# A change to a kernel

A Trainium2 kernel in raw Bass. Each change is traced through the code before it is run; then its result is given, and at the end why.

## The inputs

From the reference program:

~~~python
D_MODEL = 2048
BATCH = 1
SEQ = 256
DEPTH = 2
SSM_WIDTH = D_MODEL // 2
SSM_GROUP = 16
SSM_GROUPS = SSM_WIDTH // SSM_GROUP
SSM_STATE = 64
ATTN_WIDTH = D_MODEL - SSM_WIDTH
HEAD_DIM = 64
ATTN_HEADS = ATTN_WIDTH // (2 * HEAD_DIM)
MIX_WIDTH = SSM_WIDTH + ATTN_WIDTH
IN_WIDTH = 2 * SSM_WIDTH + 4 * ATTN_WIDTH
ROPE_THETA = 10000.0
Q_BLOCK = 128
NORM_EPS = 1e-6
DT_MIN = 1e-3
DT_MAX = 1e-1
DEPTH_2 = 1
CHUNK = 64
PLE_DIM = 256
RW_HEADS = 16
RW_HEAD_DIM = 64
RW_WIDTH = RW_HEADS * RW_HEAD_DIM
RW_DECAY_LORA = 64
RW_A_LORA = 64
RW_GATE_LORA = 160
RW_GN_EPS = 64e-5
RW_COLS = 3 * RW_WIDTH + RW_DECAY_LORA + RW_A_LORA + RW_GATE_LORA
RW_SPLITS = (RW_WIDTH, 2 * RW_WIDTH, 3 * RW_WIDTH, 3 * RW_WIDTH + RW_DECAY_LORA, 3 * RW_WIDTH + RW_DECAY_LORA + RW_A_LORA)
MLA_HEADS = 8
MLA_Q_RANK = 512
MLA_KV_RANK = 512
MLA_NOPE = 128
MLA_ROPE = 64
MLA_V = 128
MLA_COLS = MLA_Q_RANK + MLA_KV_RANK + MLA_ROPE
ROPE_BASE = 10000.0
GATE_COLS = 2 * D_MODEL
D_FF = 5632
def setup_inputs(seed=0):
    out = dict(first_inputs(seed))
    for name, value in second_inputs(seed + 1).items():
        if name != "x":
            out[name + "_2"] = value
    return out
def setup_inputs(seed=0):
    import zlib
    import numpy as np
    out = dict(_drawn_inputs(seed))
    spreads = {}
    factors = {'norm_g': 6.398,
     'ssm_a_re': 64.0,
     'ssm_a_im': 58.544,
     'ssm_b_re': 64.0,
     'ssm_b_im': 64.0,
     'ssm_c_re': 64.0,
     'ssm_c_im': 64.0,
     'ssm_log_step': 64.0,
     'b_glu': 8.0,
     'lam_q1': 3.916,
     'lam_k1': 8.0,
     'lam_q2': 8.0,
     'sub_g': 8.0,
     'rw_w2_2': 28.853,
     'rw_lnx_w_2': 32.752,
     'rw_lnx_b_2': 34.368,
     'mla_q_norm_2': 8.0,
     'mla_kv_norm_2': 8.0,
     'post_mix_norm_2': 3.713,
     'pre_ffn_norm_2': 3.775,
     'conv_b_2': 3.839,
     'post_ffn_norm_2': 18.195,
     'ple_norm_2': 23.62,
     'rw_k_k_2': 3.755,
     'rw_k_a_2': 2.902,
     'rw_r_k_2': 2.995}
    for name, (base, spread) in spreads.items():
        noise = np.random.default_rng([zlib.crc32(name.encode()), seed]).standard_normal(out[name].shape)
        drawn = base * np.exp(spread * noise) if base else spread * noise
        out[name] = __import__('jax').numpy.asarray(drawn.astype(out[name].dtype))
    for name, factor in factors.items():
        out[name] = (out[name] * factor).astype(out[name].dtype)
    return out
~~~

## The kernel

This version passes the check below. Parts that the changes do not touch are left out, as marked.

~~~python
import math
from contextlib import ExitStack
import numpy as np
import concourse.bass as bass
from concourse import mybir
F32 = mybir.dt.float32
FR = mybir.dt.float32r
I32 = mybir.dt.int32
ALU = mybir.AluOpType
ACT = mybir.ActivationFunctionType
AX = mybir.AxisListType.X
MUL, ADD, SUB, MAX, MIN = ALU.mult, ALU.add, ALU.subtract, ALU.max, ALU.min
# ... lines 13 to 20 left out
for _n, _c in PARAMS:
# ... lines 22 to 29 left out
CCOL = {}
NCON = 0
for _n, _c in CONSTS:
    CCOL[_n] = NCON
# ... lines 34 to 76 left out
    put("quad", np.broadcast_to(p[:, None] % 32 == 0, (128, 3)))
    put("nsgn", np.where(top, -1, 1))
    put("cm", np.broadcast_to(np.arange(32) > 0, (128, 32)))
    return c
NR = 3
# ... lines 82 to 88 stand in the diff
    def __init__(self, at):
        self.at = at
    def alloc(self, n):
        assert not self.at < N1 < self.at + n
        self.at += n
        assert self.at <= N1 + N2, self.at
        return self.at - n
_c = Cursor(0)
RING = _c.alloc(NR * UNIT)
X = _c.alloc(4096)
PAR = _c.alloc(NPAR)
CON = _c.alloc(NCON)
COS = _c.alloc(256)
SIN = _c.alloc(256)
MODC = _c.alloc(96)
GP = _c.alloc(16)
RS = _c.alloc(256)
RS2 = _c.alloc(256)
LAM = _c.alloc(4)
CA = _c.alloc(16)
# ... lines 109 to 117 stand in the diff
WI2 = _c.alloc(512)
APR = _c.alloc(768)
APT, ASM, ANM, ASS, AMH = ACC + 512, ACC + 896, ACC + 904, ACC + 912, ACC + 916
# ... lines 121 to 128 stand in the diff
_c = Cursor(BASE)
AR, BK, Y, G = (_c.alloc(n) for n in (4096, 4096, 2048, 2048))
KPE, KPZ, LO, GD, GD2 = (_c.alloc(256) for _ in range(5))
PL, OMM, OKA, W0H = (_c.alloc(n) for n in (64, 27, 8, 16))
TMPS = _c.at
DD, OO, MRB, DT, MRK, EE, D2, D2T = (_c.alloc(512) for _ in range(8))
Q0T, QTT, BTM = (_c.alloc(n) for n in (768, 768, 1024))
BT, KTT, KE, VTK = (_c.alloc(256) for _ in range(4))
_c = Cursor(TMPS)
LD, CU, AA, KK, RT1, RT2, LW = (_c.alloc(n) for n in (256, 256, 256, 256, 256, 256, 384))
ST_ = DD
QN, QP, KN, VV2 = AR, AR + 2048, BK, BK + 2048
CQ = TMPS + 1536
MPR, MPT, MSM, MNM = TMPS + 1024, TMPS + 1408, TMPS + 1792, TMPS + 1800
GT = TMPS
MO = BK
_c = Cursor(BASE)
FO, FT, EM, PP = (_c.alloc(n) for n in (4096, 1536, 4096, 512))
# ... lines 147 to 149 left out
class Mem:
    def __init__(self, nc, ctx):
        self.ar = ctx.enter_context(nc.sbuf_tensor("arena", [128, N1], F32))
        self.fr = ctx.enter_context(nc.sbuf_tensor("rounded", [128, NF], FR))
        with nc.sbuf_tensor("upper", [128, N2], F32) as up:
# ... lines 155 to 157 left out
        self.scr_u = nc.dram_tensor("scr_u", (2, 1024, 256), F32).ap()
        self.scr_y = nc.dram_tensor("scr_y", (2, 1024, 256), F32).ap()
# ... lines 160 to 171 left out
    def V(self, off, *dims, p0=0, np_=128):
        t, n, o = (self.ar, N1, off) if off < N1 else (self.up, N2, off - N1)
        return bass.AP(tensor=t, offset=p0 * n + o, ap=[[n, np_]] + self.steps(dims))
    def R(self, off, *dims, np_=128):
        t, n, o = (self.fr, NF, off) if off < NF else (self.upr, N2, off - NF)
        return bass.AP(tensor=t, offset=o, ap=[[n, np_]] + self.steps(dims))
    def B(self, bank, off, *dims, p0=0, np_=128):
        return bass.AP(tensor=self.ps, offset=p0 * 4096 + bank * 512 + off, ap=[[4096, np_]] + self.steps(dims))
    def par(self, name, j=0, np_=128, p0=0):
        return self.V(PAR + PCOL[name] + j, 1, np_=np_, p0=p0)
    def con(self, name, n=None, j=0, np_=128, p0=0):
        return self.V(CON + CCOL[name] + j, n or dict(CONSTS)[name], np_=np_, p0=p0)
# ... lines 184 to 225 left out
        self.o, self.name, self.l, self.n, self.bank, self.before = o, name, l, n, bank, before
        self.kind = "xf" if (name, l) == ("w_outm", 1) else kind_of(name, n)
        self.slots = {}
class Timeline:
# ... lines 230 to 234 left out
        self.bgs = []
# ... lines 236 to 238 left out
        self.marks = set()
# ... lines 240 to 260 left out
    def add(self, *beat):
        self.beats.append(beat)
# ... lines 263 to 301 left out
        before, self.bank_user[b] = self.bank_user.get(b), user
# ... lines 303 to 317 left out
    def drain(self, *gens):
        while any(g in self.bgs for g in gens):
            self.bg()
# ... lines 321 to 344 left out
    def stream(self, name, l, u0, n0, nt, nk, per=8, late=None):
        held = []
        for blk in range(nt * nk):
            at = blk
            if (name, u0) in PAIRS and 8 <= blk < 24:
                at = blk + 8 if blk < 16 else blk - 8
# ... lines 351 to 382 left out
    def modulation(self, l, cols, banks):
        for n, j in enumerate(cols):
            b = banks[n % len(banks)]
            for q in range(4):
                while self.paced and len(self.order) == self.raw_at:
                    yield "wait"
# ... lines 389 to 397 left out
                if q == 2 and n and len(banks) > 1:
                    self.add("modend", l, cols[n - 1], banks[(n - 1) % 2])
                    self.marks.add(("mod", l, cols[n - 1]))
                yield "unit"
            if len(banks) == 1 or j == cols[-1]:
                self.add("modend", l, j, b)
# ... lines 404 to 420 stand in the diff
            if b % 2 and b < 15:
                both.append(self.s5_phases(l, b // 2 + 1))
            while both:
                for g in list(both):
# ... lines 425 to 441 stand in the diff
        self.add("s5_phase", l, p)
        for _ in range(4):
            yield
        self.add("s5_sine", l, p)
        yield
    def load_u8(self, l):
        for half in range(2):
            while ("w_in", l, 3 + 4 * half) not in self.marks:
                yield
            for _ in range(3 + 4 * half):
# ... lines 452 to 510 left out
    def run(self):
# ... lines 512 to 515 left out
        g5 = self.s5(0)
# ... lines 517 to 522 left out
        parts = 0
        for n, _ in enumerate(first):
# ... lines 525 to 541 left out
        gm = g_mod()
        self.paced = True
        for l in range(2):
            if l:
                self.paced = False
                self.drain(gm)
                self.banks = [0, 1, 2, 7]
                self.rms(("x", 0), ("w_outm", 0, 15))
                self.ready("w_in", 48)
                self.add("recip", ("x", 0))
                for i in range(4):
                    self.add("gp", 1, i)
# ... lines 554 to 560 stand in the diff
            ga = self.attention(l)
            self.bgs.append(ga)
            self.mod_rest = 8
            self.stream("w_in", l, 48 * l + 8, 8, 40, 16, per=2)
            while l == 0 and ("mod", 0, 11) not in self.marks:
# ... lines 566 to 577 stand in the diff
            if l:
                self.add("pos2")
            self.stream("w_outm", l, 8 * l, 0, 16, 8, per=4)
        self.ready("w_in2", 0)
        gf = self.final()
        def late():
            self.add("rms2")
            self.add("rw_zero")
            self.bgs.append(gf)
        self.stream("w_in2", 0, 0, 0, 28, 16, late=late)
        self.drain(gf)
# ... lines 589 to 593 left out
        self.drain(gr)
# ... lines 595 to 604 left out
        gm = self.mla()
        self.bgs.append(gm)
        self.stream("w_brw", 0, 0, 0, 16, 8, per=1)
        self.drain(gm)
# ... lines 609 to 665 left out
    def then_inc(self, sem, *keys):
        p = self.port
        p.signals.count(sem, 1, p.name, *keys)
        p.n[sem] = p.n.get(sem, 0) + 1
        p.newest, self.told = (sem, p.n[sem]), True
        if self.ins is not None:
            self.ins.then_inc(p.signals.sems[sem], 1)
class Port:
# ... lines 674 to 677 left out
    def wait_ge(self, sem, key):
        if self.e is not None:
            self.wait_value(sem, self.signals.value[sem, key])
# ... lines 681 to 684 left out
    def begin(self):
# ... lines 686 to 693 left out
    def dma(self, out, in_, sem, key):
        self.signals.count(sem, 16, self.name, key)
        if self.e is not None:
            self.e.dma_start(out, in_).then_inc(self.signals.sems[sem], 16)
    def tt(self, o, a, b, op):
        self.begin()
        return self.put(self.e and self.e.tensor_tensor(o, a, b, op))
    def ts(self, o, a, s1, s2, o1, o2=None):
        self.begin()
        if s2 is None:
            return self.put(self.e and self.e.tensor_scalar(o, a, s1, None, o1))
        return self.put(self.e and self.e.tensor_scalar(o, a, s1, s2, o1, o2))
    def stt(self, o, a, s, b, o1, o2):
        self.begin()
        return self.put(self.e and self.e.scalar_tensor_tensor(out=o, in0=a, scalar=s, in1=b, op0=o1, op1=o2))
# ... lines 709 to 723 left out
    def act(self, o, a, f, bias=None, scale=1.0, accum=None):
        self.begin()
        kw = {} if accum is None else {"accum_out": accum}
        if f != ACT.Copy:
            kw["bias"] = self.m.con("zero", np_=o.ap[0][1], p0=o.offset // o.ap[0][0]) if bias is None else bias
        return self.put(self.e and self.e.activation(o, a, f, scale=scale, **kw))
# ... lines 730 to 767 left out
def parted(m, tag, j):
# ... lines 769 to 778 left out
    src, to = (UT, U8) if tag[0] == "ys" else (QT, KT)
    return (m.up_tile(to, j), m.up_tile(src, j)), src + 256 * j, (tag[0], tag[1], j)
U4 = [(hd, hf) for hd in range(2) for hf in range(2)]
def tensor_program(pe, m, tl, D):
    V, R, B, con = m.V, m.R, m.B, m.con
# ... lines 784 to 842 left out
        for i, at in enumerate((RS, RS2)):
# ... lines 844 to 849 left out
    def s5_prep(l, b, i):
# ... lines 851 to 897 left out
    def att(l, h, i):
# ... lines 899 to 930 left out
    def rw(i, s, slot):
        Rf, Kf, Vf = AR + 512 * i + 256, BK + 512 * i + 256, Y + 256 * i
        Af, Bf = AR + 512 * i, BK + 512 * i
        def half(base, hd, hf, *dims):
# ... lines 935 to 1049 left out
    def rw_post(i, s):
# ... lines 1051 to 1056 left out
        if s < 2:
            src = Y + 512 * i if s == 0 else MRB
# ... lines 1059 to 1097 left out
    play = dict(mm=mm, ev=ev, mod=mod, modend=modend, sq=sq, rms=rms, rms2=rms2, rmsf=rmsf, lam=lam, s5_prep=s5_prep, s5_run=s5_run, att=att,
# ... lines 1099 to 1107 left out
def scalar_program(act, m, tl, D):
    V, R, B, con, par = m.V, m.R, m.B, m.con, m.par
    def begin():
# ... lines 1111 to 1116 left out
        act.act(V(BASE, 16), V(PAR + PCOL["c"], 16), ACT.Tanh, bias=V(LAM, 1), scale=0.5).then_inc("mod_act", "silu")
        act.wait_ge("l_con", 0)
        act.wait_ge("l_par", 0)
    def hi(p):
        u, src = half_at(tl, p)
        act.wait_ge(f"ring{tl.place[u]}", u)
        if p >= NS:
            act.wait_ge("mm", ("half", p - NS))
        act.act(R(p % NS * 2 * HALF, HALF), V(src, HALF), ACT.Copy).then_inc("w_hi", p)
# ... lines 1126 to 1132 left out
    def sq(tag, k):
        act.wait_ge("l_x", 0)
        act.act(V(UT + 256 * k, 256), V(X + 256 * k, 256), ACT.Square).then_inc("norm_act", ("sq", tag, k))
    def rms(tag, total):
        act.wait_ge("norm_pe", tag)
        act.act(V(RS, 256), B(3, 0, 256), ACT.Sqrt, bias=con("eps"), scale=1.0 / 2048).then_inc("norm_act", ("sqrt", tag))
    def rms2():
        act.wait_ge("norm_pe", "h2")
        act.act(V(RSH, 256), B(3, 0, 256), ACT.Sqrt, bias=V(LAM, 1), scale=1.0 / 2048)
        act.act(V(RS, 256), B(3, 256, 256), ACT.Sqrt, bias=con("eps"), scale=1.0 / 2048).then_inc("norm_act", ("sqrt", "h2"))
    def h(l, k):
# ... lines 1144 to 1147 left out
        act.act(hi, V(UT + 256 * k, 256), ACT.Identity, bias=V(MODC + 48 * l + k, 1)).then_inc("h_act", (l, k))
    def hf(k):
        act.wait_ge("x_dve", ("mo", k // 4))
        act.wait_ge("mm", ("out", tl.out_of["w_out2", 0, 15].o))
        act.act(m.HT(k)[0], V(X + 256 * k, 256), ACT.Copy, scale=par("pre_ffn", k)).then_inc("h_act", ("f", k))
    def sqf(g):
        act.act(V(AR + 1024 * g, 1024), V(X + 1024 * g, 1024), ACT.Square).then_inc("norm_act", ("sqf", g))
    def rmsf():
        act.wait_ge("norm_pe", "hf")
        act.act(V(RS, 256), B(3, 0, 256), ACT.Sqrt, bias=con("eps"), scale=1.0 / 2048).then_inc("norm_act", ("sqrt", "hf"))
# ... lines 1158 to 1171 left out
    def part(tag, j):
        to, src, key = parted(m, tag, j)
# ... lines 1174 to 1183 left out
        elif tag == "p":
            act.wait_ge("l_p", 0)
        elif tag[0] == "ys":
            act.wait_ge("s5_dve", ("out", tag[1], j))
# ... lines 1188 to 1194 stand in the diff
        if i == 2:
            act.wait_ge("s5_dve", ("arg", l))
            act.act(V(PK, 576), V(PK, 576), ACT.Exp).then_inc("s5_act", ("pk", l))
            act.act(V(EM1, 64), V(RE, 64), ACT.Tanh, scale=0.5).then_inc("s5_act", ("tanh", l))
        if i in (4, 5):
            act.wait_ge("s5_dve", ("p", l, i - 4))
            at = (P1, P2)[i - 4]
            act.act(V(at, 576), V(at, 576), ACT.Sin).then_inc("s5_act", ("p", l, i - 4))
        if i == 6:
            for j, at in enumerate((CO, SI, T2)):
                act.wait_ge("s5_dve", ("trig", l, j))
                act.act(V(at, 64), V(at, 64), ACT.Sin).then_inc("s5_act", ("trig", l, j))
    def s5_prep(l, b, i):
        CC, VX, WI, CT, NST, ST, D0 = SETS[b % 2]
        if i == 5:
            act.wait_ge("s5_pe", ("vx", l, b))
            act.act(V(VX, 512), B(4, 0, 512), ACT.Copy).then_inc("s5_act", ("vx", l, b))
        if i == 7:
# ... lines 1213 to 1215 left out
            act.act(V(KS + 112, (240, 4), (1, 128), np_=16), B(4, 0, 4, 128, np_=16), ACT.Copy).then_inc("s5_act", ("ks", l, b))
    def s5_sine(l, p):
        both = lambda at: V(at, (CT1 - ARE, 2), (1, 128))
        act.wait_ge("s5_dve", ("ph", l, p))
        act.act(both(ARE), both(ARE), ACT.Sin, bias=con("hpi"), scale=-1.0)
        act.act(both(ARE + 128), both(ARE + 256), ACT.Sin, scale=con("nsgn"))
        act.act(both(ARE + 256), both(ARE + 256), ACT.Sin, scale=con("sgn")).then_inc("s5_act", ("ph", l, p))
    def s5_run(l, b, i):
        for at, pe_key, to, src, key in ((1, "x", XT, 0, "xt"), (5, "y", YT, 128, "yt"), (7, "yu", U8 + 128 * b, 0, "y")):
# ... lines 1225 to 1235 stand in the diff
            for mp in range(2):
                for qb in range(2):
                    n = 2 * mp + qb
                    p = V(APR + 384 * mp + 128 * qb, 128 * (qb + 1))
# ... lines 1240 to 1259 left out
    def rw_first():
        act.wait_ge("ev_dve", ("ev", tl.out_of["w_in2", 0, 26].o))
        act.act(V(LO, 256, np_=64), V(LO, 256, np_=64), ACT.Tanh)
        act.act(V(GD, 256), V(GD, 256), ACT.Tanh, scale=0.5)
        act.act(V(GD2, 256, np_=32), V(GD2, 256, np_=32), ACT.Tanh, scale=0.5).then_inc("rw_act", "lora")
    def rw(i, s, slot):
        if s == 1:
            act.wait_ge("rw_pe", ("d", i))
            act.act(V(LD, 256), B(3, 0, 256), ACT.Tanh, bias=V(W0H + i, 1), scale=0.5)
            act.act(V(AA, 256), B(4, 0, 256), ACT.Tanh, bias=V(W0H + 8 + i, 1), scale=0.5).then_inc("rw_act", ("ld", i))
# ... lines 1270 to 1295 left out
        if s == 8:
            act.wait_ge("rw_pe", ("s5", i))
# ... lines 1298 to 1307 left out
    def rw_post(i, s):
        if s == 2:
            act.wait_ge("rw_pe", ("var", i))
            act.act(V(DT, 512), B(4, 0, 512), ACT.Sqrt, bias=con("gneps"), scale=1.0 / 64).then_inc("rw_act", ("std", i))
# ... lines 1312 to 1331 left out
    def ev(t, ph):
# ... lines 1333 to 1375 left out
        elif t.kind == "xf" and ph == 1:
# ... lines 1377 to 1379 left out
            act.act(V(tile_ready(act, t.slots[1]), 256), x, ACT.Square, scale=par("final_g", n)).then_inc("sq_act", key)
# ... lines 1381 to 1400 left out
        elif t.kind in ("up0", "up1"):
            j, part = n // 2, n % 2
            if ph == 1:
                act.wait_ge("ev_rs", key)
                if j:
                    act.wait_ge("f_dve", ("gf"[part], j - 1))
                act.act(V(FT + 256 * part, 256), V(TMP + 256 * t.slots[0][0], 256), ACT.Identity, bias=par("conv_b", j + 44 * part),
                        scale=V(PAR + PCOL["conv_w"] + j + 44 * part + 176, 1)).then_inc("ev_act", key)
            if part == 0 and ph == 2:
                act.wait_ge("f_dve", ("q", j))
                act.act(V(FT + 512, 256), V(FT + 512, 256), ACT.Tanh).then_inc("f_act", ("t", j))
# ... lines 1412 to 1420 left out
        elif t.kind == "d1" and ph == 1:
            square(t, FO + 256 * n, "ev_dve")
            act.act(V(FO + 256 * n, 256), V(FO + 256 * n, 256), ACT.Copy, scale=par("post_ffn", n)).then_inc("g_act", key)
        elif t.kind == "pg" and ph == 2:
            square(t, EM + 256 * n, "em_dve")
            act.act(V(EM + 256 * n, 256), V(EM + 256 * n, 256), ACT.Copy, scale=par("ple_norm", n)).then_inc("g_act", key)
    play = dict(begin=begin, hi=hi, modrow=modrow, sq=sq, rms=rms, rms2=rms2, rmsf=rmsf, h=h, hf=hf, sqf=sqf, xs=xs, lam=lam, tables=tables, part=part,
                s5_setup=s5_setup, s5_prep=s5_prep, s5_sine=s5_sine, s5_run=s5_run, s5_out=s5_out, att=att, rw_first=rw_first, rw=rw,
                rw_post=rw_post, cq=cq, mla=mla, ev=ev)
    for beat, *of in tl.beats:
        if beat in play:
            play[beat](*of)
    act.begin()
def rw_place(n):
    return (AR + 512 * n + 256 if n < 8 else BK + 512 * (n - 8) + 256 if n < 16 else Y + 256 * (n - 16) if n < 24
            else (LO, GD, GD2)[n - 24])
# ... lines 1437 to 1459 stand in the diff
        dve.tt(lo, src, hi.bitcast(F32), SUB).then_inc("rhs", key)
    def begin():
        dve.memset(V(LAM, 1), 0.0).then_inc("mod_dve", "zero")
        dve.wait_ge("mod_act", "silu")
        dve.ts(V(BASE, 16), V(BASE, 16), 0.5, 0.5, MUL, ADD)
# ... lines 1465 to 1467 left out
    def lo(p):
        u, src = half_at(tl, p)
        dve.wait_ge("w_hi", p)
        off = p % NS * 2 * HALF
        dve.tt(R(off + HALF, HALF), V(src, HALF), R(off, HALF).bitcast(F32), SUB).then_inc("w_lo", p)
# ... lines 1473 to 1479 left out
    def rms2():
        dve.wait_ge("sum_pool", ("ev", tl.out_of["w_outm", 1, 15].o))
        dve.stt(V(RS, 256), V(RS2, 256), 1e-6, V(RS, 256), MUL, ADD).then_inc("norm_dve", "mixed")
# ... lines 1483 to 1487 left out
        dve.tt(V(QT, 2, np_=64), V(PAR + PCOL["lam"], 2, np_=64), V(PAR + PCOL["lam"] + 2, 2, np_=64), MUL)
# ... lines 1489 to 1496 left out
    def tables(which, i):
# ... lines 1498 to 1503 left out
        sin_arg(V(COS, 256), V(t + 256, 256), V(t + 512, 256), 0.25, con("hpi")).then_inc("table_dve", (which, 0))
        sin_arg(V(SIN, 256), V(t + 256, 256), V(t + 512, 256), 0.0, con("zero")).then_inc("table_dve", (which, 1))
# ... lines 1506 to 1508 left out
    def h(l, k):
# ... lines 1510 to 1512 left out
        for j in ([k] if k % 4 == 0 and l == 0 or k == 0 else []) + ([k + 1] if k < last else []):
            dve.stt(V(UT + 256 * j, 256), V(X + 256 * j, 256), V(GP + j, 1), V(RS, 256), MUL, MUL).then_inc("h_dve", (l, j))
        dve.wait_ge("h_act", (l, k))
        dve.stt(lo, t, V(MODC + 48 * l + k, 1), hi.bitcast(F32), ADD, SUB).then_inc("rhs", ("h", l, k))
    def hf(k):
        hi, lo = m.HT(k)
        dve.wait_ge("h_act", ("f", k))
        dve.stt(lo, V(X + 256 * k, 256), par("pre_ffn", k), hi.bitcast(F32), MUL, SUB).then_inc("rhs", ("hf", k))
    def xs(g):
        hi, lo = m.HT4(g)
        dve.wait_ge("part_act", ("xs", g))
        dve.tt(lo, V(X + 1024 * g, 1024), hi.bitcast(F32), SUB).then_inc("rhs", ("xs", g))
    def fin(k):
        x = V(X + 256 * k, 256)
        dve.stt(x, x, V(PAR + PCOL["final_g"] + k, 1), V(RS, 256), MUL, MUL).then_inc("x_dve", ("fin", k))
# ... lines 1528 to 1560 stand in the diff
            dve.stt(V(CO, 64), V(T2, 64), -2.0, V(CO, 64), MUL, ADD)
            dve.stt(V(SI, 64), V(EM1, 64), 1.0, V(SI, 64), ADD, MUL)
            dve.tt(V(T1, 64), V(ARE, 64), V(ARE, 64), MUL)
# ... lines 1564 to 1569 stand in the diff
            dve.tt(V(QR, 64), V(QR, 64), V(T1, 64), MUL)
            dve.tt(V(QI, 64), V(SI, 64), V(ARE, 64), MUL)
# ... lines 1572 to 1583 stand in the diff
        CC, VX, WI, CT, NST, ST, D0 = SETS[b % 2]
        g0 = 4 * b
        BC = BC0 + 256 * (b % 2)
        def pw(base, n):
# ... lines 1588 to 1590 left out
        if i == 0:
            dve.wait_ge(f"l_bc{b % 2}", (l, b))
            dve.ts(V(BC + 128, 128), V(BC + 128, 128), con("sgn"), None, MUL)
# ... lines 1594 to 1598 left out
        if i == 2:
            dve.tt(V(VV, 512), V(VV, 512), V(TM, 512), ADD).then_inc("s5_dve", ("vv", l, b))
# ... lines 1601 to 1603 left out
        if i == 3:
            dve.tt(V(TM, 4, 9, 16), pw(P2, 9), ch(BC + 192, 9), MUL)
            dve.tt(V(CC, 576), V(CC, 576), V(TM, 576), ADD).then_inc("s5_dve", ("cc", l, b))
    def s5_phase(l, p):
        gap, first = CT1 - ARE, 8 * p + 4
        both = lambda at: V(at, (gap, 2), (1, 128))
        turns = lambda a: V(a + first, (-4, 2), (1, 4), (0, 32))
# ... lines 1611 to 1615 left out
        dve.stt(both(ARE), both(ARE + 256), -1.0, both(ARE + 256), MUL, MAX).then_inc("s5_dve", ("ph", l, p))
    def s5_run(l, b, i):
        CC, VX, WI, CT, NST, ST, D0 = SETS[b % 2]
        if i == 3:
            two = lambda a: V(a, (0, 2), (1, 128))
            dve.wait_ge("s5_pe", ("xs", l, b))
            dve.wait_ge("s5_act", ("ph", l, b // 2))
            dve.tt(V(ZZ, 2, 128), B(3, 256, 2, 128), two(CT), MUL)
            dve.tt(V(ZY, 2, 128), B(3, 256, 2, 128), V(NST, 2, 128), MUL)
            dve.tt(V(ZZ, 2, 128), V(ZZ, 2, 128), V(ZY + 128, (-128, 2), (1, 128)), ADD)
            for at in (0, 128):
                dve.scan(V(ZY + at, 128), V(D0, 128), V(ZZ + at, 128))
            dve.tt(V(ZZ, 2, 128), V(ZY, 2, 128), V(CT, (ST - CT, 2), (1, 128)), MUL)
            if b:
# ... lines 1630 to 1650 stand in the diff
                dve.wait_ge("att_pe", ("s", l, h, mp))
            dve.tt(V(APR, (384, 2), (256, 2), (1, 128)), B(5, 0, (512, 2), (256, 2), (1, 128)),
                   V(CON + CCOL["caus"], (0, 2), (0, 2), (1, 128)), ADD)
            dve.copy(V(APR + 128, (384, 2), (1, 128)), B(5, 128, (512, 2), (1, 128)))
        if i == 2:
            for qb in range(2):
                dve.red(V(ANM + qb, (2, 2)), V(APR + 128 * qb, (384, 2), (1, 128 * (qb + 1))), MAX)
            dve.ts(V(ANM + 4, 4), V(ANM, 4), -64 ** -0.5, None, MUL).then_inc("att_dve", ("nm", l, h))
        if i == 4:
            dve.wait_ge("att_act", ("p", l, h))
            dve.recip(V(ASM + 4, 4), V(ASM, 4))
            dve.ts(V(ASM + 6, 2), V(ASM + 6, 2), V(LAM + l, 1), None, MUL).then_inc("att_dve", ("r", l, h))
        if i == 6:
            dve.wait_ge("att_act", ("w", l, h))
            dve.stt(V(APR, 128), V(APR, 128), V(ASM + 4, 1), V(APR + 384, 128), MUL, SUB)
            dve.stt(V(APR + 128, 256), V(APR + 128, 256), V(ASM + 5, 1), V(APR + 512, 256), MUL,
                    SUB).then_inc("att_dve", ("w", l, h))
        if i == 14:
            dve.wait_ge("att_pe", ("yt", l, h))
            dve.wait_ge("l_z", ("att", l, h))
            dve.stt(V(QT + 256 * h, 256), B(6, 0, 256), V(LAM + 2 + l, 1), V(GB, 256), MUL, MUL).then_inc("att_dve", ("y", l, h))
    def glu_first(l):
# ... lines 1673 to 1675 left out
        dve.ts(V(GP, 8), V(PAR + PCOL["b_glu"] + l * 16 + 8, 8), 0.5, None, MUL).then_inc("glu_dve", ("gp", l))
# ... lines 1677 to 1681 left out
        dve.memset(V(KPZ, 256, np_=64), 0.0).then_inc("rw_dve", "init")
    def rw_first():
        dve.wait_ge("rw_act", "lora")
        dve.ts(V(GD, 256), V(GD, 256), 0.5, 0.5, MUL, ADD)
        dve.ts(V(GD2, 256, np_=32), V(GD2, 256, np_=32), 0.5, 0.5, MUL, ADD).then_inc("rw_dve", "gd")
    def rw(i, s, slot):
# ... lines 1688 to 1699 left out
        if s == 2:
# ... lines 1701 to 1704 left out
            dve.stt(V(RT2, 256), V(Rf, 256), par("r_k", i), V(Kf, 256), MUL, MUL).then_inc("rw_dve", ("rk", i))
# ... lines 1706 to 1712 left out
        if s == 3:
            dve.tt(V(LD, 256), V(CU, 256), V(LD, 256), SUB).then_inc("rw_dve", ("ld2", i))
# ... lines 1715 to 1788 left out
    def cq(g):
# ... lines 1790 to 1792 left out
        for k in range(4):
            src = V(CQ + 1024 * g + 256 * k, 256)
# ... lines 1795 to 1812 left out
    def post(tag, g):
        src, stream, sem = {"mo": (MO, "w_out2", "ev_act"), "fo": (FO, "w_down1", "g_act"), "em": (EM, "w_pg", "g_act")}[tag]
# ... lines 1815 to 1823 left out
    def ev(t, ph):
# ... lines 1825 to 1827 left out
        if t.kind in ("rw", "kpe", "cq", "gate", "up0", "up1") and ph == 0:
            np_ = 32 if t.kind == "rw" and n == 26 else 128
            at = tile_ready(dve, t.slots[0])
# ... lines 1831 to 1864 left out
        elif t.kind in ("xa", "xo", "xf"):
# ... lines 1866 to 1871 left out
            if ph == 2 and t.kind == "xf":
                hi, lo = m.HT(n)
                dve.wait_ge("h_act", (2, n))
                dve.stt(lo, x, V(GPM + n, 1), hi.bitcast(F32), MUL, SUB).then_inc("rhs", ("h", 2, n))
        elif t.kind == "rw" and ph == 2:
# ... lines 1877 to 1879 left out
            dve.stt(o, V(TMP + 256 * t.slots[0][0], 255, np_=np_), par("mu", n, np_=np_), o, MUL, ADD).then_inc("ev_dve", key)
        elif t.kind == "cq" and ph == 2:
            add_square(t, (n - 28) % 4 == 0, (RS, RS2)[(n - 28) // 4])
        elif t.kind in ("brw", "bmla"):
            g = n if t.kind == "brw" else 16 + n
            gt, mx = V(GT + 256 * (g % 4), 256), V(mix_tile(n), 256)
            if ph == 0:
                dve.wait_ge("mm", ("out", t.o))
                dve.wait_ge(f"l_gt{g % 4}", g)
                if t.kind == "brw":
                    dve.stt(mx, gt, 1.0, pv, ADD, MUL).then_inc("ev_dve", key)
                else:
                    dve.stt(gt, gt, 1.0, pv, ADD, MUL).then_inc("ev_dve", key)
# ... lines 1893 to 1897 left out
        elif t.kind in ("up0", "up1") and ph == 2:
            j, part = n // 2, n % 2
            w, o = PAR + PCOL["conv_w"] + j + 44 * part, FT + 256 * part
            dve.wait_ge("ev_act", key)
            at = TMP + 256 * t.slots[0][0]
            dve.stt(V(o + 1, 255), V(at, 255), V(w + 88, 1), V(o + 1, 255), MUL, ADD)
            dve.stt(V(o + 2, 254), V(at, 254), V(w, 1), V(o + 2, 254), MUL, ADD).then_inc("ev_dve", key)
# ... lines 1905 to 1909 left out
            else:
                f = V(FT + 768 + 256 * (j % 2), 256)
                dve.stt(f, V(FT + 512, 256), 0.5, V(o, 256), MUL, MUL).then_inc("f_dve", ("f", j))
        elif t.kind == "up0" and ph == 3:
            q = V(FT + 512, 256)
            dve.wait_ge("f_act", ("t", n // 2))
            dve.stt(q, q, 1.0, V(FT, 256), ADD, MUL).then_inc("f_dve", ("g", n // 2))
        elif t.kind == "up1" and ph == 4:
# ... lines 1918 to 1920 left out
            dve.tt(lo, V(FT + 768 + 256 * (j % 2), 256), hi.bitcast(F32), SUB).then_inc("rhs", ("ft", j))
# ... lines 1922 to 1929 left out
        elif t.kind == "pg":
            x = V(EM + 256 * n, 256)
            if ph == 1:
                dve.wait_ge("ev_act", key)
                dve.stt(x, s, 1.0, x, ADD, MUL).then_inc("em_dve", key)
            if ph == 3:
                add_square(t, n == 0, RS2)
    play = dict(begin=begin, lo=lo, modend=modend, recip=recip, rms2=rms2, lam=lam, tables=tables, gp=gp, h=h, hf=hf, xs=xs, fin=fin, part=part,
                s5_setup=s5_setup, s5_prep=s5_prep, s5_phase=s5_phase, s5_run=s5_run, s5_out=s5_out, att=att, glu_first=glu_first,
                rw_zero=rw_zero, rw_first=rw_first, rw=rw, rw_seq=rw_seq, rw_post=rw_post, cq=cq, mla=mla, post=post, ev=ev)
    for beat, *of in tl.beats:
        if beat in play:
            play[beat](*of)
    dve.begin()
def gpsimd_program(pool, m, tl, D):
    V = m.V
    def pos2():
        pool.wait_ge("mm", ("out", tl.out_of["w_glu", 1, 15].o))
        pool.dma(V(G, 256).bitcast(I32), D["pos2"], "l_pos", 2)
    def begin():
# ... lines 1950 to 1956 stand in the diff
            pool.dma(V(ARE, 192), D["ssm_a"][l], "l_s5", l)
    def bc(l, b):
        pool.dma(V(BC0 + 256 * (b % 2), 256), D["ssm_bc"][l * 16 + b], f"l_bc{b % 2}", (l, b))
    def s5_first(l):
        if l:
            pool.wait_ge("s5_dve", ("set", l))
        for b in range(2):
            bc(l, b)
    def s5_prep(l, b, i):
        WI = SETS[b % 2][2]
        if i == 3 and b < 14:
            pool.wait_ge("s5_dve", ("cc", l, b))
            bc(l, b + 2)
        if i == 7:
            pool.wait_ge("s5_act", ("ks", l, b))
            if b >= 2:
# ... lines 1973 to 1986 stand in the diff
            pool.wait_ge(f"sl{t.slots[0][0]}", ("ev", t.o))
            if h:
                pool.wait_ge("att_dve", ("y", l, h - 1))
            elif l:
                pool.wait_ge("glu_dve", ("y", 0, 7))
            pool.dma(V(GB, 256), m.scr_z[l, 8 + h], "l_z", ("att", l, h))
        if i == 11:
            pool.wait_ge("att_act", ("ss", l, h))
            pool.ts(V(ASS, 2), V(ASS, 2), 1e-6, None, ADD).then_inc("att_pool", ("sum", l, h))
            pool.wait_ge("att_pool", ("sum", l, h))
            pool.tt(V(ASS + 2, 2), V(ASS, 2), V(AMH, 2), ALU.pow).then_inc("att_pool", ("rs", l, h))
    def rw_first():
# ... lines 1999 to 2008 left out
    def extras(i):
        b, g = (DD, OO) if i % 2 == 0 else (MRK, EE)
        for place, at, sem in ((b, 40, f"l_bo{i % 2}"), (g, 32, f"l_gg{i % 2}")):
            for n in range(2):
                pool.wait_ge(*spilled[at + 2 * i + n])
            pool.dma(V(place, 2, 256), m.scr_g[at + 2 * i:at + 2 * i + 2].rearrange("n p t -> p n t"), sem, i)
# ... lines 2015 to 2081 left out
        elif t.kind == "brw":
            gate(n)
        elif t.kind == "bmla" and ph == 0:
            gate(16 + n)
# ... lines 2086 to 2092 stand in the diff
            play[beat](*of)
def sync_program(sp, m, tl, D, out):
    V = m.V
    def fetch(u):
# ... lines 2097 to 2100 left out
        elif v >= 0:
            p = next(p for p, x in enumerate(tl.part) if x == (v, 1))
            sp.wait_ge("w_lo", p)
        sp.dma(V(ring_at(tl, u), UNIT), D["w_down" if name[:6] == "w_down" else name][i], f"ring{tl.place[u]}", u)
    def s5_u8(l, half):
        for j in range(4 * half, 4 * half + 4):
            sp.wait_ge(f"u{j}", l)
        for q in range(8):
            src = bass.AP(tensor=m.scr_u.tensor, offset=m.scr_u.offset + l * 262144 + half * 131072 + (7 - q) * 32,
# ... lines 2110 to 2115 left out
    play = dict(fetch=fetch, s5_u8=s5_u8, post=post)
# ... lines 2117 to 2120 left out
def build_program(nc, D, out):
# ... lines 2122 to 2124 left out
    with ExitStack() as ctx:
# ... lines 2126 to 2136 left out
        with nc.Block() as block:
            @block.sync
            def _(e):
                sync_program(port("sp", e), m, tl, D, out)
            @block.tensor
            def _(e):
                tensor_program(port("pe", e), m, tl, D)
            @block.scalar
            def _(e):
                scalar_program(port("act", e), m, tl, D)
            @block.vector
            def _(e):
                vector_program(port("dve", e), m, tl, D)
            @block.gpsimd
            def _(e):
# ... lines 2152 to 2164 left out
def arrange(i):
# ... lines 2166 to 2174 left out
    src = {
# ... lines 2176 to 2239 left out
~~~

## The check

Each version is built for the chip and then run in the instruction-level simulator with its race detector on. The run must end, and the outputs must be finite and agree with the reference within bounds. A version can fail by a data race, a semaphore race, a deadlock, NaN or inf, wrong values, a read of memory that it has not written, or a refusal by the build. The simulator fills memory that was never written with NaN and refuses most reads of bytes that still belong to an earlier tile.

## Change 1, to the kernel above

~~~diff
--- before.py
+++ after.py
@@ -82,7 +82,7 @@
 UNIT = 2048
 NS = 4
 HALF = 1024
-N1, N2 = 25348, 11264
+N1, N2 = 25348, 11392
 NF = NS * 2 * HALF + 2 * 4096
 HS = NS * 2 * HALF
 class Cursor:
@@ -109,9 +109,9 @@
 TMP = _c.alloc(1024)
 BASE = _c.at
 ACC = _c.alloc(1024)
-IM, QR, QI, R8, ARE, AIM, STP, RE, TH, T1, T2, CO, SI, EM1 = (_c.alloc(64) for _ in range(14))
+IM, R8, ARE, AIM, STP, RE, TH, T1, T2, CO, SI, EM1 = (_c.alloc(64) for _ in range(12))
 P1, P2, PK = (_c.alloc(576) for _ in range(3))
-BC0, BB = _c.alloc(512), _c.alloc(128)
+BC0, GS = _c.alloc(512), _c.alloc(256)
 CC1, VV, VX1, WI1, TM, KS = (_c.alloc(n) for n in (576, 512, 512, 512, 576, 960))
 CT1 = _c.alloc(512)
 ZZ, ZY = _c.alloc(256), _c.alloc(256)
@@ -121,8 +121,9 @@
 _c = Cursor(N1)
 UT, U8, QT, KT, VT_ = (_c.alloc(2048) for _ in range(5))
 GB, FREE = _c.alloc(512), _c.alloc(512)
+QR, QI = _c.alloc(64), _c.alloc(64)
 KB, VB, PQ = VT_, VT_ + 512, VT_ + 1024
-XT, YT, SN = BB, SI, QR
+XT, YT, SN = CON + CCOL["spare"], SI, QR
 GPM = CA
 RSH = CON + CCOL["spare"]
 SETS = ((CC1, VX1, WI1, CT1, CT1 + 128, CT1 + 256, CT1 + 384), (PK, FREE, WI2, ARE, ARE + 128, ARE + 256, ARE + 384))
@@ -404,17 +405,21 @@
                 self.marks.add(("mod", l, j))
                 yield "end"
     def s5(self, l):
-        for i in range(8):
-            self.add("s5_setup", l, i)
-            yield
-            if l:
-                yield
+        for i, parts in enumerate((1, 2, 1, 4, 3, 2, 1, 5)):
+            for part in range(parts):
+                self.add("s5_setup", l, i, part)
+                if l or part == parts - 1:
+                    yield
+                if l:
+                    yield
         self.add("s5_first", l)
         for x in self.s5_prepare(l, 0):
             yield
         for x in self.s5_phases(l, 0):
             yield
         while ("u8", l, 0) not in self.marks:
+            yield
+        for _ in range(6):
             yield
         for b in range(16):
             both = [self.s5_follow(l, b)] + ([self.s5_prepare(l, b + 1)] if b < 15 else [])
@@ -425,17 +430,27 @@
                     if next(g, self) is self:
                         both.remove(g)
                 yield
-        self.add("s5_y", l)
-        for _ in range(20):
-            yield
-        for j in range(9):
-            self.add("s5_out", l, j)
-            yield
-            yield
-            if j:
-                self.add("part", ("ys", l), j - 1)
-            yield
-            yield
+            self.marks.add(("s5", l, b))
+    def s5_back(self, l):
+        for half in range(2):
+            while ("s5", l, 8 * half + 7) not in self.marks:
+                yield
+            self.add("s5_y", l, half)
+            for _ in range(14):
+                yield
+            self.add("s5_yr", l, half)
+            for _ in range(8):
+                yield
+            for j in range(4 * half, 4 * half + 4):
+                self.add("s5_out", l, j, 0)
+                for _ in range(3):
+                    yield
+                self.add("s5_out", l, j, 1)
+                for _ in range(2):
+                    yield
+                self.add("part", ("ys", l), j)
+                for _ in range(3):
+                    yield
     def s5_phases(self, l, p):
         for _ in range(10 if p else 0):
             yield
@@ -554,7 +569,8 @@
                 for k in range(16):
                     self.add("h", l, k)
             else:
-                self.bgs += [g5, gm]
+                gy = self.s5_back(0)
+                self.bgs += [g5, gy, gm]
             self.bgs.append(self.load_u8(l))
             self.mod_rest = 4
             self.stream("w_in", l, 48 * l, 0, 8, 16, per=4)
@@ -566,12 +582,12 @@
                 self.bg()
             self.drain(ga)
             self.stream("w_outa", l, 8 * l, 0, 16, 8, per=2)
-            self.drain(g5)
+            self.drain(g5, gy)
             self.add("glu_first", l)
             self.mod_rest = 2
             if l == 0:
-                g5 = self.s5(1)
-                self.bgs.append(g5)
+                g5, gy = self.s5(1), self.s5_back(1)
+                self.bgs += [g5, gy]
             self.mod_rest = 4
             self.stream("w_glu", l, 8 * l, 0, 16, 8, per=4)
             self.mod_rest = 4
@@ -1188,7 +1204,9 @@
         elif tag[0] == "att":
             act.wait_ge("att_dve", ("y", tag[1], j))
         act.act(to[0], V(src, 256), ACT.Copy).then_inc("part_act", key)
-    def s5_setup(l, i):
+    def s5_setup(l, i, part):
+        if part:
+            return
         if i == 0:
             act.wait_ge("l_s5", l)
             act.act(V(STP, 64), V(STP, 64), ACT.Exp).then_inc("s5_act", ("step", l))
@@ -1225,11 +1243,10 @@
             if i == at:
                 act.wait_ge("s5_pe", (pe_key, l, b))
                 act.act(V(to, 128), B(3, src, 128), ACT.Copy).then_inc("s5_act", (key, l, b))
-    def s5_out(l, j):
-        if j < 8:
-            s = TM + 256 * (j % 2)
+    def s5_out(l, j, part):
+        if part == 0:
             act.wait_ge("s5_dve", ("gelu", l, j))
-            act.act(V(s, 256), V(s, 256), ACT.Tanh).then_inc("s5_act", ("gelu", l, j))
+            act.act(V(GS, 256), V(GS, 256), ACT.Tanh).then_inc("s5_act", ("gelu", l, j))
     def att(l, h, i):
         if i == 3:
             act.wait_ge("att_dve", ("nm", l, h))
@@ -1437,23 +1454,29 @@
 PI_LO = 3.1415925
 def vector_program(dve, m, tl, D):
     V, R, B, con, par = m.V, m.R, m.B, m.con, m.par
-    def reduce_angle(o, th, k, turns):
+    def turns_of(k, th, turns):
         if isinstance(turns, float) and turns == 0.0:
             dve.ts(k, th, 1.0 / (2 * math.pi), 12582912.0, MUL, ADD)
         else:
             dve.ts(k, th, 1.0 / (2 * math.pi), turns, MUL, ADD)
             dve.ts(k, k, 12582912.0, None, ADD)
         dve.ts(k, k, -12582912.0, None, ADD)
+    def turned(o, th, k):
         c1 = 6.28125
         c2 = float(np.float32(np.round((2 * math.pi - c1) * 2 ** 20) / 2 ** 20))
         c3 = 2 * math.pi - c1 - c2
         dve.stt(o, k, -c1, th, MUL, ADD)
         dve.stt(o, k, -c2, o, MUL, ADD)
         return dve.stt(o, k, -c3, o, MUL, ADD)
+    def bounded(o, rad):
+        dve.ts(o, o, rad, PI_LO, ADD, MIN)
+        return dve.ts(o, o, -PI_LO, None, MAX)
+    def reduce_angle(o, th, k, turns):
+        turns_of(k, th, turns)
+        return turned(o, th, k)
     def sin_arg(o, th, k, turns, rad):
         reduce_angle(o, th, k, turns)
-        dve.ts(o, o, rad, PI_LO, ADD, MIN)
-        return dve.ts(o, o, -PI_LO, None, MAX)
+        return bounded(o, rad)
     def low(dst, src, key):
         dve.wait_ge("part_act", key)
         hi, lo = dst
@@ -1528,33 +1551,44 @@
     def part(tag, j):
         to, src, key = parted(m, tag, j)
         low(to, V(src, 256), key)
-    def s5_setup(l, i):
-        if i == 1:
+    def s5_setup(l, i, part):
+        if i == 1 and part == 0:
             dve.wait_ge("s5_act", ("step", l))
             dve.tt(V(RE, 64), V(ARE, 64), V(STP, 64), MUL)
             dve.tt(V(TH, 64), V(AIM, 64), V(STP, 64), MUL)
             reduce_angle(V(IM, 64), V(TH, 64), V(T1, 64), 0.0)
+        if i == 1 and part == 1:
             dve.tt(V(TM, 64, 9), V(IM, (1, 64), (0, 9)), V(CON + CCOL["kk9"], (0, 64), (1, 9)), MUL)
             dve.tt(V(PK, 64, 9), V(RE, (1, 64), (0, 9)), V(CON + CCOL["kk9"], (0, 64), (1, 9)), MUL).then_inc("s5_dve", ("arg", l))
-        if i == 3:
+        if i == 3 and part == 0:
             dve.wait_ge("s5_act", ("pk", l))
             dve.copy(V(R8, 64), V(PK + 8, (9, 64)))
             dve.wait_ge("s5_act", ("tanh", l))
             dve.ts(V(T1, 64), V(EM1, 64), -1.0, 1.0, MUL, ADD)
             dve.recip(V(T1, 64), V(T1, 64))
             dve.stt(V(EM1, 64), V(EM1, 64), 2.0, V(T1, 64), MUL, MUL)
-            sin_arg(V(P1, 576), V(TM, 576), V(CC1, 576), con("ph1"), con("ph1r")).then_inc("s5_dve", ("p", l, 0))
-        if i == 4:
-            sin_arg(V(P2, 576), V(TM, 576), V(CC1, 576), con("ph2"), con("ph2r")).then_inc("s5_dve", ("p", l, 1))
-        if i == 5:
+        if i == 3 and part == 1:
+            turns_of(V(CC1, 576), V(TM, 576), con("ph1"))
+        if i == 3 and part == 2:
+            turned(V(P1, 576), V(TM, 576), V(CC1, 576))
+        if i == 3 and part == 3:
+            bounded(V(P1, 576), con("ph1r")).then_inc("s5_dve", ("p", l, 0))
+        if i == 4 and part == 0:
+            turns_of(V(CC1, 576), V(TM, 576), con("ph2"))
+        if i == 4 and part == 1:
+            turned(V(P2, 576), V(TM, 576), V(CC1, 576))
+        if i == 4 and part == 2:
+            bounded(V(P2, 576), con("ph2r")).then_inc("s5_dve", ("p", l, 1))
+        if i == 5 and part == 0:
             sin_arg(V(CO, 64), V(IM, 64), V(T1, 64), 0.25, con("hpi")).then_inc("s5_dve", ("trig", l, 0))
+        if i == 5 and part == 1:
             sin_arg(V(SI, 64), V(IM, 64), V(T1, 64), 0.0, con("zero")).then_inc("s5_dve", ("trig", l, 1))
             dve.ts(V(T2, 64), V(IM, 64), 0.5, None, MUL).then_inc("s5_dve", ("trig", l, 2))
         if i == 6:
             dve.wait_ge("s5_act", ("p", l, 1))
             dve.tt(V(P1, 576), V(P1, 576), V(PK, 576), MUL)
             dve.tt(V(P2, 576), V(P2, 576), V(PK, 576), MUL)
-        if i == 7:
+        if i == 7 and part == 0:
             dve.wait_ge("s5_act", ("trig", l, 2))
             dve.tt(V(T2, 64), V(T2, 64), V(T2, 64), MUL)
             dve.tt(V(CO, 64), V(CO, 64), V(EM1, 64), MUL)
@@ -1564,6 +1598,7 @@
             dve.tt(V(T2, 64), V(AIM, 64), V(AIM, 64), MUL)
             dve.tt(V(T1, 64), V(T1, 64), V(T2, 64), ADD)
             dve.recip(V(T1, 64), V(T1, 64))
+        if i == 7 and part == 1:
             dve.tt(V(QR, 64), V(CO, 64), V(ARE, 64), MUL)
             dve.tt(V(T2, 64), V(SI, 64), V(AIM, 64), MUL)
             dve.tt(V(QR, 64), V(QR, 64), V(T2, 64), ADD)
@@ -1572,12 +1607,15 @@
             dve.tt(V(T2, 64), V(CO, 64), V(AIM, 64), MUL)
             dve.tt(V(QI, 64), V(QI, 64), V(T2, 64), SUB)
             dve.tt(V(QI, 64), V(QI, 64), V(T1, 64), MUL)
+        if i == 7 and part in (2, 3):
             p1, p2 = V(P1, (9, 64), (1, 8)), V(P2, (9, 64), (1, 8))
             qr, qi = V(QR, (1, 64), (0, 8)), V(QI, (1, 64), (0, 8))
-            for j, (one, two, op) in enumerate(((p1, p2, ADD), (p2, p1, SUB))):
-                dve.tt(V(PQ + 512 * j, 64, 8), one, qr, MUL)
-                dve.tt(V(TM, 64, 8), two, qi, MUL)
-                dve.tt(V(PQ + 512 * j, 512), V(PQ + 512 * j, 512), V(TM, 512), op)
+            one, two, op = ((p1, p2, ADD), (p2, p1, SUB))[part - 2]
+            at = PQ + 512 * (part - 2)
+            dve.tt(V(at, 64, 8), one, qr, MUL)
+            dve.tt(V(TM, 64, 8), two, qi, MUL)
+            dve.tt(V(at, 512), V(at, 512), V(TM, 512), op)
+        if i == 7 and part == 4:
             dve.memset(V(KS, 960, np_=16), 0.0)
             dve.memset(V(SN, 128), 0.0).then_inc("s5_dve", ("set", l))
     def s5_prep(l, b, i):
@@ -1630,21 +1668,17 @@
                 dve.wait_ge("s5_pe", ("y", l, b - 1))
             dve.tt(V(SN + 1, (32, 4), (1, 31)), V(ZZ, (32, 4), (1, 31)), V(ZZ + 128, (32, 4), (1, 31)),
                    SUB).then_inc("s5_dve", ("sn", l, b))
-    def s5_out(l, j):
-        if j:
-            i = j - 1
-            s, y = V(TM + 256 * (i % 2), 256), V(U8 + 256 * i, 256)
-        if j < 8:
-            if j == 0:
-                dve.wait_ge("s5_yt", l)
-            yj, sj = V(U8 + 256 * j, 256), V(TM + 256 * (j % 2), 256)
-            dve.stt(yj, V(UT + 256 * j, 256), par("ssm_d", l * 8 + j), yj, MUL, ADD)
+    def s5_out(l, j, part):
+        yj, sj, uj = V(U8 + 256 * j, 256), V(GS, 256), V(UT + 256 * j, 256)
+        if part == 0:
+            dve.wait_ge("s5_yt", (l, j // 4))
+            dve.stt(yj, uj, par("ssm_d", l * 8 + j), yj, MUL, ADD)
             dve.tt(sj, yj, yj, MUL)
             dve.ts(sj, sj, 0.044715 * GELU_C, GELU_C, MUL, ADD)
             dve.tt(sj, sj, yj, MUL).then_inc("s5_dve", ("gelu", l, j))
-        if j:
-            dve.wait_ge("s5_act", ("gelu", l, i))
-            dve.stt(V(UT + 256 * i, 256), s, 1.0, y, ADD, MUL).then_inc("s5_dve", ("out", l, i))
+        else:
+            dve.wait_ge("s5_act", ("gelu", l, j))
+            dve.stt(uj, sj, 1.0, yj, ADD, MUL).then_inc("s5_dve", ("out", l, j))
     def att(l, h, i):
         if i == 1:
             for mp in range(2):
@@ -1950,7 +1984,7 @@
         pool.dma(V(QT + 8, 256).bitcast(I32), D["pos1"], "l_pos", 1)
         pool.memset(V(AMH, 2), -0.5).then_inc("att_pool", "half")
         pool.wait_ge("att_pool", "half")
-    def s5_setup(l, i):
+    def s5_setup(l, i, part):
         if i == 0:
             if l:
                 pool.wait_ge("s5_dve", ("out", 0, 7))
@@ -1973,14 +2007,16 @@
                 pool.wait_ge("s5_pe", ("y", l, b - 2))
             for q in range(8):
                 pool.dma(V(WI, 4, 128, p0=16 * q, np_=16), V(KS + 112 - 112 + 16 * q, (240, 4), (1, 128), np_=16), "s5_wi", (l, b, q))
-    def s5_y(l):
-        pool.wait_ge("s5_act", ("y", l, 15))
+    def s5_y(l, half):
+        pool.wait_ge("s5_act", ("y", l, 8 * half + 7))
         for q in range(8):
-            dst = bass.AP(tensor=m.scr_y.tensor, offset=m.scr_y.offset + l * 262144 + q * 32,
-                          ap=[[256, 16], [4096, 64], [1, 32]])
-            pool.dma(dst, V(U8, 64, 32, p0=16 * q, np_=16), "s5_y8", (l, q))
-        pool.wait_ge("s5_y8", (l, 7))
-        pool.dma(V(U8, 8, 256), m.scr_y[l].rearrange("(j p) t -> p j t", p=128), "s5_yt", l)
+            dst = bass.AP(tensor=m.scr_y.tensor, offset=m.scr_y.offset + l * 262144 + half * 131072 + q * 32,
+                          ap=[[256, 16], [4096, 32], [1, 32]])
+            pool.dma(dst, V(U8 + 1024 * half, 32, 32, p0=16 * q, np_=16), f"s5_y8{half}", (l, q))
+    def s5_yr(l, half):
+        pool.wait_ge(f"s5_y8{half}", (l, 7))
+        src = m.scr_y[l, 512 * half:512 * half + 512].rearrange("(j p) t -> p j t", p=128)
+        pool.dma(V(U8 + 1024 * half, 4, 256), src, "s5_yt", (l, half))
     def att(l, h, i):
         if i == 0:
             t = tl.out_of["w_in", l, 8 + 4 * h + 3]
@@ -2086,7 +2122,7 @@
     for beat, *of in tl.beats:
         if beat == "rw" and of[1] in (1, 2):
             spilled[(32, 40)[of[1] - 1] + of[0]] = (f"sl{of[2][0]}", ("rw", of[0], of[1]))
-    play = dict(begin=begin, pos2=pos2, s5_setup=s5_setup, s5_first=s5_first, s5_prep=s5_prep, s5_y=s5_y, att=att, rw_first=rw_first,
+    play = dict(begin=begin, pos2=pos2, s5_setup=s5_setup, s5_first=s5_first, s5_prep=s5_prep, s5_y=s5_y, s5_yr=s5_yr, att=att, rw_first=rw_first,
                 rw=rw, rw_post=rw_post, cq=cq, sqf=sqf, ff_first=ff_first, ev=ev)
     for beat, *of in tl.beats:
         if beat in play:
~~~

### Trace

1. Hunks in order.
 - N2 goes from 11264 to 11392.
 - QR and QI (64 each) leave the lower arena for the end of the upper one. BB (128) becomes GS (256). XT moves to the `spare` constant columns, and SN still equals QR.
 - `s5` splits setup into parts, adds six yields and sets `("s5", l, b)` marks. A new generator `s5_back` does the output work per half.
 - `run` adds `gy` to `bgs` and to the drain.
 - ACT and DVE `s5_setup`/`s5_out` take a part, the gelu scratch moves from TM to GS, and the angle helpers are split.
 - Pool `s5_y` works per half on `s5_y80`/`s5_y81`; the new `s5_yr` signals `s5_yt` with key `(l, half)`.

2. Space. The lower arena loses 128 (QR, QI) and gains 128 (BB 128 to GS 256), so its cursor total is unchanged. IM to EM1 is now 12 x 64. Upper: 5 x 2048 + 2 x 512 + 128 = 11392, equal to N2. The three tensors take (25348 + 16384 + 11392) x 4 = 212496 bytes per partition. The Trainium skill gives about 208 KiB usable after the descriptor scratch. The margin is about 300 bytes; it fits unless an unprinted tensor takes more.

3. Do overlays that rely on adjacency survive? SETS[1] uses ARE to ARE+511: ARE, AIM, STP, RE, TH, T1, T2, CO are eight neighbours, 512 columns. YT = SI needs 128: SI and EM1 are adjacent. SN = QR needs 128: QR and QI are adjacent in the upper arena, and `V` picks `up` for offsets at or above N1. CC1 and everything after it keep their old addresses, since -128 and +128 cancel. All intact.

4. XT at `spare`. ACT writes 128 columns there in `s5_run`; `RSH` starts on the same columns and is 256 wide. The first RSH write is in `rms2`, added by `late()` in the w_in2 stream, after `self.drain(g5, gy)` for l = 1. The constant load is covered by `act.wait_ge("l_con", 0)`. Whether unprinted code uses `spare` or the old BB is not shown.

5. Setup parts across engines. ACT returns for part > 0, so its work sits at part 0. At i = 4 it waits `("p", l, 0)`, which DVE signals at i = 3 part 3, an earlier beat. At i = 5 it waits `("p", l, 1)`, signalled at i = 4 part 2, also earlier. At i = 6 the three `trig` keys come from i = 5 parts 0 and 1. DVE i = 6 waits `("p", l, 1)` from ACT i = 5, and i = 7 waits `("trig", l, 2)` from ACT i = 6. Pool's i = 0 has one part, so its DMA is issued once. No wait looks forward.

6. Does a split leave scratch exposed for l = 1, where other beats interleave? CC1 is live over i = 3 parts 1 to 3 and i = 4 parts 0 to 2; T1 over i = 7 parts 0 and 1; TM from i = 1. Their printed users are other S5 beats. `s5(1)` is created only after `s5(0)` and its `gy` are drained, and `s5_prep` comes after setup in the same generator. QR and QI are written at part 1, read at parts 2 and 3, and SN is cleared at part 4: correct order on DVE. Part 2 computes p1*qr + p2*qi into PQ, part 3 p2*qr - p1*qi into PQ+512, matching the removed loop.

7. Half geometry. ACT writes `U8 + 128 * b`; b = 0..7 fills columns 0..1023, groups 0..31. The store reads `U8 + 1024*half` as 32 x 32 and writes group stride 4096, half offset 32 x 4096 = 131072. The readback takes rows 512*half onward, 512 x 256 = 131072 elements, into four 256-wide tiles, j = 4*half to 4*half+3. First (l=0, half 0), last (l=1, half 1, offset 393216) and middle cases stay inside 524288 elements.

8. May U8 half 0 be overwritten while b = 8..15 run? The store waits `("y", l, 7)`, and PE has finished the inputs of b <= 7 by then, since their columns already hold y. The reload waits `s5_y80` key `(l, 7)`, all eight stores, 128 counts per layer; the Trainium skill says only the full count means landed. Later ACT writes of `s5_run` go to columns 1024 and up. UT tiles 0..3 were stored before `s5_u8(l, 0)`, which waits `u0`..`u3`, so rewriting UT in `s5_out` follows that read.

9. Can the two `s5_yt` increments confuse DVE's wait for `(l, 0)`? Values for l = 0 are 16 and 32. Pool itself never waits on `s5_yt`, so two loads in flight would be the partial-count hazard. The first half reaches `s5_out(l, 0, 0)` 22 yields after mark 7, while `s5` still has eight blocks of several yields each. DVE therefore passes the wait before its `sn` for b = 15, which PE y, ACT `("y", l, 15)` and Pool's half 1 store follow. The load of half 1 comes after. `bg()` is not printed, but its pacing would have to be very uneven to reverse this. Across layers, setup waits `("out", 0, 7)`, which follows `(0, 1)`.

10. GS. DVE part 0 writes GS and signals `gelu`; ACT applies Tanh in place and signals; DVE part 1 waits, reads, signals `out`. The next j's first write is later on DVE, after ACT is known finished. TM is no longer shared with `s5_prep`, which now overlaps. GS lies between BC0 and CC1, with no other printed alias.

11. `part` for `("ys", l)`: ACT waits `("out", l, j)`, writes hi into U8 tile j after `yj` was read, and DVE then writes lo into UT tile j in place. For j = 3 this is columns 768 to 1023 of U8, not half 1. glu consumers come after `drain(g5, gy)`.

12. Deadlock: mark `("s5", l, 7)` is set after the follow generator for b = 7 ends, and `gy` issues its beats later, so no printed wait of its beats points to a later beat. In layer 1 the same `gy` object, created in layer 0's branch, is drained; its marks carry l.

13. Weighing. The riskiest new access is the reload of U8 half 0 during the second half's recurrence, closed by `pool.wait_ge(f"s5_y8{half}", (l, 7))` and disjoint columns. Leftover risks are the shared `s5_yt` count under unprinted pacing, the thin space margin and unseen users of `spare`. A pass is expected.

Verdict before the run: it passes the check (chance of passing: 79 in 100).

### Result

The version passed the check. It also gave the right result on a Trainium2 chip.

## Why change 1 passed

A near version failed with a data race:

~~~text
RaceCondition: Single-core race (core 0)
WRITE(upper) without proper synchronization with prior op READ(upper) which is PE instruction #2115, but this WRITE is only synchronized with PE instructions through #2087.
Prior Instruction I-3602 :  PE Matmult out=[dt.float32@acc_set+394752:[[4096, 32], [1, 128]]] in=[dt.float32@upper_set+11136:[[11472, 128], [1, 128]], dt.float32@upper_set+3296:[[11472, 128], [1, 32]]] start_tensor_calc=True stop_tensor_calc=True tile_size=(128, 32) tile_position=(0, 96)  update:S[s_s5_pe]++1
[cut]
~~~

From that version to this one:

~~~diff
--- before.py
+++ after.py
@@ -83,5 +83,5 @@
 NS = 4
 HALF = 1024
-N1, N2 = 25348, 11472
+N1, N2 = 25348, 11392
 NF = NS * 2 * HALF + 2 * 4096
 HS = NS * 2 * HALF
@@ -110,7 +110,7 @@
 BASE = _c.at
 ACC = _c.alloc(1024)
-IM, QR, QI, R8, ARE, AIM, STP, RE, TH, T1, T2, CO, SI, EM1 = (_c.alloc(64) for _ in range(14))
+IM, R8, ARE, AIM, STP, RE, TH, T1, T2, CO, SI, EM1 = (_c.alloc(64) for _ in range(12))
 P1, P2, PK = (_c.alloc(576) for _ in range(3))
-BC0, BB = _c.alloc(512), _c.alloc(128)
+BC0, GS = _c.alloc(512), _c.alloc(256)
 CC1, VV, VX1, WI1, TM, KS = (_c.alloc(n) for n in (576, 512, 512, 512, 576, 960))
 CT1 = _c.alloc(512)
@@ -118,11 +118,11 @@
 WI2 = _c.alloc(512)
 APR = _c.alloc(768)
-GS = N1 + 11216
 APT, ASM, ANM, ASS, AMH = ACC + 512, ACC + 896, ACC + 904, ACC + 912, ACC + 916
 _c = Cursor(N1)
 UT, U8, QT, KT, VT_ = (_c.alloc(2048) for _ in range(5))
 GB, FREE = _c.alloc(512), _c.alloc(512)
+QR, QI = _c.alloc(64), _c.alloc(64)
 KB, VB, PQ = VT_, VT_ + 512, VT_ + 1024
-XT, YT, SN = BB, SI, QR
+XT, YT, SN = CON + CCOL["spare"], SI, QR
 GPM = CA
 RSH = CON + CCOL["spare"]
~~~

The easiest place to break was the gelu scratch `GS`. `s5_back` now runs `s5_out` for half 0 while `s5` is still at later blocks, and no wait printed in `s5_out` orders its first GS write against the PE reads of those blocks. It must therefore share no bytes with a live S5 buffer. `BC0, GS = _c.alloc(512), _c.alloc(256)` ensures that, giving GS 256 lower-arena columns that no other S5 buffer uses. Moving `QR, QI` to the end of the upper arena and `XT` to the `spare` columns makes the room.

The near version had `GS = N1 + 11216`, upper columns 11216 to 11471. `FREE` starts at 5 x 2048 + 512 = 10752 and ends at 11263, so 48 columns overlapped. FREE is `VX` in `SETS[1]`, used by odd blocks. The message's Matmult reads `upper_set+11136` for 128 columns, which is FREE+384 to its end. Its other operand, `upper_set+3296`, is U8 + 9 x 128 + 96, block 9. The printed message does not show the writing instruction; it is likely the first GS write in `s5_out`, `dve.tt(sj, yj, yj, MUL)`, ordered only after PE #2087 and not #2115.

The deciding rule comes from the message: a write must be synchronized with another engine's prior read of the same bytes. The overlap is arithmetic from the code.

The trace in hindsight. The forecast was right. Step 10 decided it: it follows GS through DVE, ACT and DVE and finds it "between BC0 and CC1, with no other printed alias". Within the S5 layout that is the property the near version lacked, but as written it is false: GS is columns 4032 to 4287 from `BASE`, which `AR` and `BK`, and later `FO` and `FT`, also cover. Those buffers belong to stages after `self.drain(g5, gy)`. Step 13 ranks a different access, the U8 reload, as riskiest; that is a judgement.

Step 6 is false: "CC1 is live over i = 3 parts 1 to 3 and i = 4 parts 0 to 2". `bounded` does not touch CC1, so it is live over parts 1 to 2 and parts 0 to 1.

The pass settles for this build that the space of step 2 fits, and shows no conflict from `spare` users in step 4. Step 9 rested on the unprinted pacing of `bg()`; this schedule raised no semaphore race.

To carry over. When a scratch buffer is given a hand-written offset and its user is moved to overlap another stage, compare its column range with every allocation in that arena, here 11216 against FREE's end at 11263.
